# A change to a kernel

A Trainium2 kernel in Tile. Each change is traced through the code before it is run; then its result is given, and at the end why.

## The inputs

From the reference program:

~~~python
D_MODEL = 1024
BATCH = 1
SEQ = 512
DEPTH = 1
GRID_W = 64
CTX_LEN = 256
EPS = 1e-6
N_MOD = 6
SSD_HEADS = 16
SSD_HEAD_DIM = 64
SSD_INNER = SSD_HEADS * SSD_HEAD_DIM
SSD_GROUPS = 2
SSD_REP = SSD_HEADS // SSD_GROUPS
SSD_STATE = 128
SSD_CONV = 5
SSD_CHUNK = 128
SSD_XBC = SSD_INNER + 2 * SSD_GROUPS * SSD_STATE
CONV_DIM = 768
CONV_WIDTH = 31
POOL_DIM = 768
POOL_WINDOWS = (2, 4, 8, 16)
POOL_GROUPS = len(POOL_WINDOWS)
POOL_GROUP_DIM = POOL_DIM // POOL_GROUPS
POOL_OUT_DIM = D_MODEL // POOL_GROUPS
N_BRANCH = 3
FFN_HIDDEN = -(-(8 * D_MODEL) // (3 * 256)) * 256
IN_WIDTHS = (SSD_INNER, SSD_XBC, 2 * SSD_HEADS, 2 * CONV_DIM, POOL_DIM, N_BRANCH * D_MODEL)
IN_DIM = sum(IN_WIDTHS)
SPLIT_POINTS = tuple(int(v) for v in np.cumsum(IN_WIDTHS)[:-1])
kernel_name = 'hybrid_ssd_conformer_pool_dit_block'
_first_inputs = setup_inputs
~~~

## The kernel

This version passes the check below. Parts that the changes do not touch are left out, as marked.

~~~python
from collections import deque
from contextlib import ExitStack, contextmanager
import concourse.bass as bass
import concourse.tile as tile
from concourse import mybir
from concourse._compat import with_exitstack
F32 = mybir.dt.float32
F32R = mybir.dt.float32r
AF = mybir.ActivationFunctionType
ALU = mybir.AluOpType
P = 128
T = 512
TC = 256
KT = 8
EPS = 1e-6
NFF = 22
PLAIN_HEAD = 3
PLAIN_TAIL = 1
NW = 8
NM = 3
GATES_BEFORE_LN = 5
WOUT_HALVED = 3
CONV_STEPS_EARLY = (30, 18)
CONV_STEPS_XBC = (0, 0, 0, 1, 1, 1, 2, 2, 2, 2, 2, 2)
TAILS_KEPT_XBC = (1, 1, 1, 1, 1, 0, 0, 0, 0, 0, 0, 0)
I_CV, I_PL, I_XBC, I_Z, I_G1, I_G0 = 0, 12, 26, 38, 46, 54
VEC_FIELDS = [
# ... lines 28 to 30 left out
    ("final_g", 8),
    ("conv_b", 12),
    ("conv_w", 60),
    ("dw_b", 6),
    ("dw_w", 186),
    ("ln_g", 6),
    ("ln_b", 6),
    ("pool_s", 8),
    ("ssd_g", 8),
    ("rowmask", 4),
]
VEC_OFF = {}
_o = 0
for _n, _w in VEC_FIELDS:
    VEC_OFF[_n] = _o
    _o += _w
NVEC = _o
@with_exitstack
def hybrid_block(ctx, tc, x, cx, cck, cc, wad, wada, vec, prm, cst, inv, onehot, win, wdt, wcv, wpl, wso, wout, wgu, wdn, out):
    nc = tc.nc
    class Ordered:
        def __init__(self, engine):
            self.engine = engine
        def __getattr__(self, name):
            op = getattr(self.engine, name)
            return lambda *a, **k: tc.keep_in_program_order(op(*a, **k))
    V, S, PE = (Ordered(e) for e in (nc.vector, nc.scalar, nc.tensor))
    per = ctx.enter_context(tc.tile_pool(name="per", bufs=1))
    psum = ctx.enter_context(tc.tile_pool(name="psum", bufs=1, space=bass.MemoryType.PSUM))
    dram = ctx.enter_context(tc.tile_pool(name="dram", bufs=1, space=bass.MemoryType.DRAM))
    uid = [0]
    def nm(s):
        uid[0] += 1
        return f"{s}_{uid[0]}"
    def pt(pool, shape, tag, bufs, dt=F32):
        return pool.tile(shape, dt, tag=tag, name=nm(tag), bufs=bufs)
    def mmp():
        return pt(psum, [P, T], "mm", 3)
    def psp():
        return pt(psum, [P, T], "ps", 4)
    def tmp():
        return pt(per, [P, T], "tmp", 4)
    vec_t = per.tile([P, NVEC], F32, tag="vec", name="vec_t")
    def vc(field, i, n=1):
        o = VEC_OFF[field] + i
        return vec_t[:, o : o + n]
    ident = per.tile([P, P], F32, tag="ident", name="ident")
    inv_t = per.tile([P, 6, 8], F32, tag="inv", name="inv_t")
    prm_t = per.tile([P, 80], F32, tag="prm", name="prm_t")
    junk = per.tile([P, 1], F32, tag="junk", name="junk")
    mean = per.tile([P, P], F32, tag="mean", name="mean")
    V.memset(mean, 1.0 / 1024)
    eps_t = per.tile([P, 1], F32, tag="eps", name="eps_t")
    V.memset(eps_t, EPS)
    mod_l = per.tile([P, 48], F32, tag="modl", name="mod_l")
    mod_c = per.tile([P, 16], F32, tag="modc", name="mod_c")
    m1_l = per.tile([P, 8], F32, tag="m1l", name="m1_l")
    m1_c = per.tile([P, 8], F32, tag="m1c", name="m1_c")
    m2_l = per.tile([P, 8], F32, tag="m2l", name="m2_l")
    neg = per.tile([P, 22], F32, tag="neg", name="neg")
    lng_n, ssg_n, fin_n = neg[:, 0:6], neg[:, 6:14], neg[:, 14:22]
    def load_raw(src, n):
        raw = pt(per, [P, 1024], "wr", 3)
        nc.sync.dma_start(raw[:, :n], src)
        return raw
    def load_unit(src, n=1024, urgent=True):
        raw = load_raw(src, n)
        hi = pt(per, [P, 1024], "whi", 3, F32R)
        lo = pt(per, [P, 1024], "wlo", 3, F32R)
        with tc.high_priority():
            S.copy(hi[:, :n], raw[:, :n])
            if urgent:
                V.tensor_tensor(lo[:, :n], raw[:, :n], hi[:, :n], ALU.subtract)
        if not urgent:
            V.tensor_tensor(lo[:, :n], raw[:, :n], hi[:, :n], ALU.subtract)
        return hi, lo
    def split(dst_hi, dst_lo, src):
        S.copy(dst_hi, src)
        V.tensor_tensor(dst_lo, src, dst_hi, ALU.subtract)
    def mm3(o, w, col, rhs, first, last):
        hi, lo = w
        rh, rl = rhs
        PE.matmul(o, hi[:, col : col + P], rh, start=first, stop=False)
        PE.matmul(o, hi[:, col : col + P], rl, start=False, stop=False)
        PE.matmul(o, lo[:, col : col + P], rh, start=False, stop=last)
    def rnorm(ms, n, r, k=1.0, alloc=tmp):
        y0 = alloc()[:, :n]
        S.activation(y0, ms, AF.Abs_reciprocal_sqrt, bias=eps_t, scale=k)
        a = alloc()[:, :n]
        V.tensor_tensor(a, y0, y0, ALU.mult)
        V.scalar_tensor_tensor(a, ms, EPS / k, a, ALU.add, ALU.mult)
        V.scalar_tensor_tensor(r, a, 3.0 / k, y0, ALU.subtract, ALU.mult)
    def sq_acc(acc, src, first, n, q=None):
        if first:
            S.activation(acc[:, :n], src, AF.Square)
        else:
            q = (tmp() if q is None else q)[:, :n]
            S.activation(q, src, AF.Square)
            V.tensor_tensor(acc[:, :n], acc[:, :n], q, ALU.add)
    ph1 = ExitStack()
    f1 = ph1.enter_context(tc.tile_pool(name="f1", bufs=1))
    def slot_a(dt=F32):
        return pt(f1, [P, 2, T], "A", 3, dt)
    def slot_w(dt=F32, shape=None):
        return pt(f1, shape or [P, T], "W", NW, dt)
    def slot_m(dt=F32, shape=None):
        return pt(f1, shape or [P, T], "M", NM, dt)
    def slot_h(shape, dt=F32):
        return pt(f1, shape, "H", 2, dt)
    def slot_c(dt=F32):
        return pt(f1, [P, 1024], "C5", 4, dt)
    def slot_x(shape):
        return pt(per, shape, "X", 1)
    hh = []
    for t in range(KT):
        hh.append((pt(per, [P, T], "hh", 8, F32R), pt(per, [P, T], "hl", 8, F32R)))
    cck_t = per.tile([P, 48], F32, tag="cck", name="cck_t")
    cct = per.tile([P, KT, 32], F32, tag="cct", name="cct")
# ... lines 149 to 152 left out
    def norm_sum(tiles, n):
        acc = pt(per, [P, T], "sum", 1)
        for t, xt in enumerate(tiles):
            sq_acc(acc, xt, t == 0, n)
        ms = psp()[:, :n]
        PE.matmul(ms, mean, acc[:, :n], start=True, stop=True)
        r = acc[:, :n]
        rnorm(ms, n, r)
        return r
    def make_h(xt, r, m1, s1, hi, lo):
        V.scalar_tensor_tensor(xt, xt, m1, r, ALU.mult, ALU.mult)
        S.activation(xt, xt, AF.Identity, bias=s1)
        split(hi, lo, xt)
    xraw = slot_x([P, 2, KT, 256])
    raws = {}
    def ada_load(i):
        raws[i] = xraw[:, i // 2 % 2] if i % 2 == 0 else slot_h([P, KT, 256])
        nc.sync.dma_start(raws[i], wad[i])
    def first_load(u):
        pre.append((load_raw(win[u], 1024), mmp()))
    keep_warm = pt(psum, [P, 4, P], "y", 1)
    def warm(n):
        for i in range(n):
            PE.matmul(keep_warm[:, i % 4, :], mean, mean, start=True, stop=True)
    def ada_mm(i):
        raw = raws[i]
        o = psp()[:, 0:256]
        for k in range(KT):
            g = slice(32 * (k % 4), 32 * (k % 4) + 32)
            PE.matmul(o[g, :], cct[:, k, :], raw[:, k, :], start=k < 4, stop=k >= 4)
        sb = slot_m()[:, 0:256]
        S.copy(sb, o)
        return sb
    def ada_out(i, sb):
        tp = psp()
        for q in range(2):
            PE.matmul(tp[:, 2 * q : 2 * q + 2], sb[:, q * P : (q + 1) * P], sel[:, 0:2], start=True, stop=True)
        t3 = tp[:, 0:4].rearrange("p (q c) -> p q c", c=2)
        bi = 8 * (1 - i % 2) + i // 2 * 2
        V.tensor_tensor(mod_l[:, bi : bi + 2], t3[:, :, 0], vc("b_ada", bi, 2), ALU.add)
        nc.vector.tensor_tensor(mod_c[:, bi : bi + 2], t3[:, :, 1], vc("b_ada", bi, 2), ALU.add)
        if i % 2 == 0:
            hs = slice(i, i + 2)
            V.scalar_tensor_tensor(m1_l[:, hs], mod_l[:, bi : bi + 2], 1.0, vc("norm1_g", i, 2), ALU.add, ALU.mult)
            V.tensor_scalar(m1_l[:, hs], m1_l[:, hs], -0.5, None, ALU.mult)
    def first(us, ks):
        for u in us:
            for k in ks:
                mm3(pre[u][1], pre[u][0], k * P, hh[k], k == 0, k == KT - 1)
    def first_split(u):
        hi, lo = pt(per, [P, 1024], "whi", 3, F32R), pt(per, [P, 1024], "wlo", 3, F32R)
        split(hi, lo, pre[u][0])
        pre[u] = (hi, lo), pre[u][1]
    def h_scale(*ts):
        for t in ts:
            V.scalar_tensor_tensor(xs[t], xs[t], m1_l[:, t : t + 1], r, ALU.mult, ALU.mult)
    def h_shift(*ts):
        for t in ts:
            s1 = mod_l[:, t : t + 1]
            S.activation(hh[t][0], xs[t], AF.Identity, bias=s1)
        for t in ts:
            s1 = mod_l[:, t : t + 1]
            V.scalar_tensor_tensor(hh[t][1], xs[t], s1, hh[t][0], ALU.add, ALU.subtract)
    def h_full(*ts):
        for t in ts:
            S.activation(xs[t], xs[t], AF.Identity, bias=mod_l[:, t : t + 1])
    def dt_mm(ks, o, h):
        for k in ks:
            g = slice(32 * (k % 4), 32 * (k % 4) + 32)
            hk = h[k] if isinstance(h, list) else h[:, k, :]
            PE.matmul(o[g, :], wdt_t[:, 32 * k : 32 * k + 32], hk, start=k < 4, stop=k >= 4)
# ... lines 224 to 247 left out
    PE.matmul(ms, mean, acc, start=True, stop=True)
# ... lines 249 to 288 left out
    V, S, PE = nc.vector, nc.scalar, nc.tensor
# ... lines 290 to 298 left out
    def drain(gen):
        for _ in gen:
            pass
    @contextmanager
    def later(n):
        keep = tc.cur_priority
        tc.cur_priority = keep + n
        yield
        tc.cur_priority = keep
    def win_tile(i, bank=mmp):
        if pre:
            return pre.pop(0)
        w = load_unit(win[i])
        o = bank()
        for k in range(KT):
            mm3(o, w, k * P, hh[k], k == 0, k == KT - 1)
        return o
    mrg = dram.tile([P, KT, 2, T], F32, name="mrg")
    gat = dram.tile([P, KT, 2, T], F32, name="gat")
    zd = dram.tile([P, KT, T], F32, name="zd")
    yd = dram.tile([P, KT, T], F32, name="yd")
    ud = dram.tile([P, 6, T], F32, name="ud")
    ltd = dram.tile([2, P, T], F32, name="ltd")
    def spill_tile(i, dst, silu):
        o = win_tile(i)
        sp = tmp()
        if silu:
            S.activation(sp, o, AF.Silu)
        else:
            S.copy(sp, o)
        nc.sync.dma_start(dst, sp)
    acc_cv = [slot_a() for _ in range(3)]
    def acv(j):
        return acc_cv[j // 2][:, j % 2, :]
    def conv31(j):
        pads, accs = [], []
        for e in range(2):
            i = 2 * j + e
            flat = pt(f1, [P, 711], "U", 2)
            pad = flat.rearrange("p (r w) -> p r w", w=79)
            nc.gpsimd.memset(pad[:, :, 0:15], 0.0)
            nc.sync.dma_start(pad[:, 0:8, 15:79], ud[:, i, :].rearrange("p (r w) -> p r w", w=64))
            def tap(k, flat=flat):
                return flat[:, k : k + 632].rearrange("p (r w) -> p r w", w=79)[:, :, 0:64]
            acc = acv(i).rearrange("p (r w) -> p r w", w=64)
# ... lines 344 to 352 left out
    convs = deque()
    def conv_steps(n, ins=None):
        with ExitStack() as st:
            st.enter_context(later(100000))
            if ins is not None:
                st.enter_context(tc.issue_after(ins.ins))
            while n and convs:
                if next(convs[0], 0) == 0:
                    convs.popleft()
                else:
                    n -= 1
    def slot_u():
        return pt(f1, [P, 711], "U", 2)[:, 0:T]
# ... lines 366 to 371 left out
        PE.matmul(mu, mean, acc, start=True, stop=True)
# ... lines 373 to 376 left out
        PE.matmul(var, mean, acc, start=True, stop=True)
# ... lines 378 to 381 left out
    def glu_pair(j):
        for i in (2 * j, 2 * j + 1):
            ob = win_tile(I_CV + 2 * i)
            sg = tmp()
            S.activation(sg, ob, AF.Sigmoid)
            oa = win_tile(I_CV + 2 * i + 1)
            V.tensor_tensor(sg, oa, sg, ALU.mult)
            nc.sync.dma_start(ud[:, i, :], sg)
        convs.append(conv31(j))
    xc = slot_x([P, 4, 1024])
    def pool_tile(i, o, res):
# ... lines 393 to 401 left out
        d3 = dst.rearrange("p (r w) -> p r w", w=64)
        def shift_add(r0, r1, d):
            V.tensor_tensor(pad[:, r0:r1, :], pad[:, r0:r1, :], pad[:, r0 + d : r1 + d, :], ALU.add)
        def put(sl, src):
            n = sl.stop - sl.start
            V.tensor_tensor(d3[sl], src, inv_t[sl, i, :].unsqueeze(2).to_broadcast([n, 8, 64]), ALU.mult)
# ... lines 408 to 436 left out
        hi, lo = p[:, 0:T], p[:, T : 2 * T]
# ... lines 438 to 440 left out
    def ctx_norm():
        x3 = xc[:, 0:2, :].rearrange("p a (t n) -> p (a t) n", n=TC)
        nc.sync.dma_start(x3, cx)
        xs_c = [x3[:, t, :] for t in range(KT)]
        r = norm_sum(xs_c, TC)
        hq = [slot_h([P, 4, 2, TC], F32R) for _ in range(2)]
        for t in range(KT):
            h = hq[t // 4][:, t % 4]
            make_h(xs_c[t], r, m1_c[:, t : t + 1], mod_c[:, t : t + 1], h[:, 0, :], h[:, 1, :])
            hc.append((h[:, 0, :], h[:, 1, :]))
    def pool_all():
        plp, waiting = [], []
        def run_pooled():
            f, m, sg = waiting.pop(0)
            f(m, sg)
        for half in range(2):
            for i in range(3 * half, 3 * half + 3):
                pool_tile(i, win_tile(I_PL + 7 * half + i - 3 * half), plp)
                if waiting:
                    run_pooled()
            praw = load_raw(wpl[half], 1024)
            pw = []
            for e in range(2):
                hi, lo = slot_w(F32R), slot_w(F32R)
                split(hi, lo, praw[:, e * T : (e + 1) * T])
                pw.append((hi, lo))
            def pooled(m, sg, pw=pw):
                oy = psp()
                for q, kt in enumerate(((0, 1), (1, 2), (3, 4), (4, 5))[m // 2]):
                    col = q * 256 + (m % 2) * P
                    mm3(oy, pw[(m // 2) % 2], col, plp[kt], q == 0, q == 1)
                gp = tmp()
                V.scalar_tensor_tensor(gp, oy, vc("pool_s", m), sg, ALU.mult, ALU.mult)
                nc.sync.dma_start(mrg[:, m, 0, :], gp)
            for m in range(4 * half, 4 * half + 4):
                o = win_tile(I_PL + 7 * half + 3 + m - 4 * half)
                sg = tmp()
                S.activation(sg, o, AF.Sigmoid)
                waiting.append((pooled, m, sg))
                if len(waiting) > 1:
                    run_pooled()
        run_pooled()
# ... lines 483 to 491 left out
    conv_steps(CONV_STEPS_EARLY[1])
    oc = psp()[:, :TC]
    dt_mm(range(KT), oc, xc[:, 0:2, :].rearrange("p a (t n) -> p (a t) n", n=TC))
    dts = f1.tile([P, 6, 32], F32, tag="dts", name="dts")
    dte = f1.tile([P, 14, 32], F32, tag="dte", name="dte")
    wdec = f1.tile([P, 6, 32], F32, tag="wdec", name="wdec")
    tri = slot_w(shape=[P, 4, P])
    nc.sync.dma_start(tri, cst[:, 1:5, :])
    u_inc, l_inc, s_gt, s_lt = (tri[:, i, :] for i in range(4))
    misc = slot_w()
    dta = misc[:, 0:192].rearrange("p (d z h) -> p d z h", d=2, h=16)
    lnd = misc[:, 192:320].rearrange("p (d z h) -> p d z h", d=2, h=16)
    ea = misc[:, 320:352]
    ones = misc[:, 384:512]
    V.memset(ones, 1.0)
    lt = [f1.tile([P, T], F32R, tag=f"lt{d}", name=f"lt{d}") for d in range(2)]
    rt = f1.tile([P, T], F32R, tag="rt", name="rt")
    rs = f1.tile([P, T], F32, tag="rs", name="rs")
    msk = f1.tile([P, P], mybir.dt.int32, tag="msk", name="msk")
    nc.sync.dma_start(rs, onehot)
    V.tensor_copy(msk, s_gt)
    def dt_all():
        n = 192
        dtrc = slot_w()[:, :TC]
        S.copy(dtrc, oc)
        pst = psp()
        for z in range(6):
            src = dtr[:, z * P : (z + 1) * P] if z < 4 else dtrc[:, (z - 4) * P : (z - 3) * P]
            PE.matmul(pst[:, z * 32 : (z + 1) * 32], src, sel, start=True, stop=True)
        v = slot_w()[:, :n]
        V.tensor_tensor(
            v.rearrange("p (z c) -> p z c", c=32),
            pst[:, :n].rearrange("p (z c) -> p z c", c=32),
            prm_t[:, 0:32].unsqueeze(1).to_broadcast([P, 6, 32]),
            ALU.add,
        )
        e = slot_w()[:, :n]
        V.scalar_tensor_tensor(e, v, -1.0, v, ALU.mult, ALU.max)
        S.activation(e, e, AF.Exp, scale=-1.0)
# ... lines 531 to 534 left out
        V.tensor_tensor(e, e, q, ALU.mult)
        t2 = slot_w()[:, :n]
        V.tensor_tensor(t2, e, e, ALU.mult)
        V.tensor_scalar(q, t2, 1.0 / 19, None, ALU.mult)
        for c in (17, 15, 13, 11, 9, 7, 5, 3):
            V.scalar_tensor_tensor(q, q, 1.0 / c, t2, ALU.add, ALU.mult)
        V.scalar_tensor_tensor(q, q, 1.0, e, ALU.add, ALU.mult)
        V.tensor_scalar(v, v, 0.0, None, ALU.max)
        V.scalar_tensor_tensor(dts.rearrange("p z c -> p (z c)"), q, 2.0, v, ALU.mult, ALU.add)
        d4 = dts.rearrange("p z (d h) -> p d z h", d=2)
        ea4 = ea.rearrange("p (d h) -> p d h", d=2)
        for d in range(2):
            V.scalar_tensor_tensor(
                dta[:, d], d4[:, d], -1.0, ea4[:, d].unsqueeze(1).to_broadcast([P, 6, 16]), ALU.mult, ALU.mult
            )
            V.tensor_scalar(lnd[:, d], d4[:, d, 0:4], 1e-37, None, ALU.max)
        lflat = misc[:, 192:320]
        S.activation(lflat, lflat, AF.Ln)
        V.tensor_scalar(lflat, lflat, -1.0, None, ALU.mult)
        pc = psp()
        p3 = pc[:, :448].rearrange("p (z c) -> p z c", c=32)
        for d, (inc, st) in enumerate(((u_inc, s_gt), (l_inc, s_lt))):
            hs = slice(16 * d, 16 * d + 16)
            PE.matmul(p3[:, 0:4, hs], inc, dta[:, d, 0:4], start=True, stop=True)
            PE.matmul(p3[:, 4:10, hs], st, dta[:, d], start=True, stop=False)
            PE.matmul(p3[:, 8 + d, hs], ones, dta[:, d, 5 - d], start=False, stop=True)
        PE.matmul(
            p3[:, 10:14, :].rearrange("p z (d h) -> p z d h", d=2),
            ones,
            dta[:, :, 0:4].rearrange("p d z h -> p z d h"),
            start=True,
            stop=True,
        )
        S.activation(dte.rearrange("p z c -> p (z c)"), pc[:, :448], AF.Exp)
        V.tensor_tensor(wdec, dts, dte[:, 4:10, :], ALU.mult)
        for d, inc in enumerate((u_inc, l_inc)):
            pads = []
            for src in (dta, lnd):
                ap = slot_m(shape=[P, 4, P])
                nc.gpsimd.memset(ap, 0.0)
                ap5 = ap.rearrange("p z (u j) -> p (z u) j", j=32)
                s5 = src[:, d, 0:4, :].rearrange("p z (u j) -> p (z u) j", j=4)
                V.tensor_copy(ap5[:, :, 0:4], s5)
                V.tensor_copy(ap5[:, :, 4:8], s5)
                pads.append(ap)
            pl = psp()
            for flat in (True, False):
                for z in range(4):
                    zs = slice(z * P, (z + 1) * P)
                    if flat:
                        PE.matmul(pl[:, zs], pads[0][:, z, :], inc, start=z == 0, stop=z == 3)
                    else:
                        PE.matmul(pl[:, zs], pads[1][:, z, :], ident, start=False, stop=z == 3, skip_group_check=True)
                hi = slot_w(F32R)
                lo = slot_w(F32R)
                S.copy(hi, pl)
                V.tensor_tensor(lo, pl, hi, ALU.subtract)
                if flat:
                    hm = slot_w()
                    S.activation(hm, hi, AF.Identity, scale=vc("rowmask", 0))
                    V.scalar_tensor_tensor(hm, lo, vc("rowmask", 1), hm, ALU.mult, ALU.add)
                    nc.sync.dma_start(ltd[d], hm)
                else:
                    hm = slot_w()
                    S.activation(hm, hi, AF.Identity, bias=vc("rowmask", 2 + d), scale=vc("rowmask", 0))
                    V.scalar_tensor_tensor(lt[d], lo, vc("rowmask", 1), hm, ALU.mult, ALU.add)
    dt_all()
    glu_pair(2)
    pool_all()
    bt = f1.tile([P, 2, T], F32, tag="bt", name="bt")
    ct = f1.tile([P, 2, T], F32, tag="ct", name="ct")
    btok = f1.tile([P, 4, 2, P], F32, tag="btok", name="btok")
    btokc = slot_w(shape=[P, 2, 2, P])
    xtok = slot_x([P, 4, 1024])
    pinit = f1.tile([P, 2, 1024], F32, tag="pinit", name="pinit")
    mark = [V.tensor_copy(junk, eps_t)]
    def conv5(i, pad, n):
        a = slot_c()
        S.activation(a[:, 0:n], pad[:, 0:n], AF.Identity, bias=vc("conv_b", i), scale=vc("conv_w", i * 5))
        for k in range(1, 5):
            tap = V.scalar_tensor_tensor(
                a[:, 0:n], pad[:, k : n + k], vc("conv_w", i * 5 + k), a[:, 0:n], ALU.mult, ALU.add
            )
            mark.append(tap)
        return a
# ... lines 620 to 686 left out
    msq = f1.tile([P, 2, T], F32, tag="msq", name="msq")
    def ssd_gen(g):
        gs = slice(g * 512, (g + 1) * 512)
        prun = slot_h([P, 4, 512])
        def h3(ap):
            return ap.rearrange("p (h c) -> p h c", c=64)
        def bc(ap):
            return ap.unsqueeze(2).to_broadcast([P, 8, 64])
        def heads(d):
            return slice(16 * d + 8 * g, 16 * d + 8 * g + 8)
        def step(d, z, src, dst):
            xw = slot_w()
            V.tensor_tensor(h3(xw), h3(xtok[:, z, gs]), bc(wdec[:, z, heads(d)]), ALU.mult)
            sp = psp()
            PE.matmul(sp, btok[:, z, g, :], xw, start=True, stop=True)
            V.tensor_tensor(h3(dst), h3(src), bc(dte[:, 10 + z, heads(d)]), ALU.mult)
            V.tensor_tensor(dst, dst, sp, ALU.add)
        pb = {3: pinit[:, 1, gs]}
        for z in (3, 2, 1):
            pb[z - 1] = prun[:, z - 1, :]
            step(1, z, pb[z], pb[z - 1])
        yield
        pf = pinit[:, 0, gs]
        for z in range(4):
            zs = slice(z * P, (z + 1) * P)
            zc = slot_w(shape=[P, 4, P])
            nc.sync.dma_start(zc, zd[:, 4 * g : 4 * g + 4, zs])
            for d in range(2):
                for uu in (2 * g, 2 * g + 1):
                    r0 = 32 * uu + 8 + 2 * d
                    nc.sync.dma_start(
                        rs[r0 : r0 + 2, :].rearrange("i (j l) -> i j l", l=P),
                        ltd[d, 32 * uu : 32 * uu + 8, zs].rearrange("(i j) l -> i j l", i=2),
                    )
            hs = slice(64 * g, 64 * g + 64)
            S.copy(rt[hs, :], rs[hs, :])
            cb = psp()
            PE.matmul(cb[:, :P], bt[:, g, zs], ct[:, g, zs], start=True, stop=True)
            cbs = pt(f1, [P, P], "cbs", 1)
            S.copy(cbs, cb[:, :P])
            cbd = pt(f1, [P, 16], "cbd", 2)
            junk = pt(f1, [P, P], "cbj", 1)
            V.tensor_tensor_reduce(junk, cbs, ident, 1.0, 0.0, ALU.mult, ALU.add, cbd[:, 8:9])
            V.scalar_tensor_tensor(
                cbd[:, 0:8], dts[:, z, heads(1)], cbd[:, 8:9], prm_t[:, 64 + 8 * g : 72 + 8 * g], ALU.mult, ALU.add
            )
            xd = slot_w()
            nc.gpsimd.tensor_tensor(h3(xd), h3(xtok[:, z, gs]), bc(cbd[:, 0:8]), ALU.mult)
            v = slot_w()
            yo = psp()
            PE.matmul(yo, ct[:, g, zs], pf, start=True, stop=True)
            V.tensor_tensor(h3(v), h3(yo), bc(dte[:, z, heads(0)]), ALU.mult)
            v2 = slot_w()
            yo = psp()
            PE.matmul(yo, ct[:, g, zs], pb[z], start=True, stop=True)
            V.tensor_tensor(h3(v2), h3(yo), bc(dte[:, z, heads(1)]), ALU.mult)
            V.tensor_tensor(v, v, xd, ALU.add)
            V.tensor_tensor(v, v, v2, ALU.add)
            if z < 3:
                dst = prun[:, 3, :] if z % 2 == 0 else pinit[:, 0, gs]
                step(0, z, pf, dst)
                pf = dst
            y = pt(psum, [P, 4, P], "y", 1)
            for q in range(4):
                PE.matmul(
                    y[:, q, :], v[:, q * P : (q + 1) * P], ident, start=q == 0, stop=False, is_transpose=True
                )
            dps = [[], []]
            for d in range(2):
                for u in range(2):
                    rows = slice(64 * g + 32 * u, 64 * g + 32 * u + 32)
                    dps[u].append(psp())
                    PE.matmul(dps[u][d], lt[d][rows, zs], rt[rows, :], start=True, stop=True)
            for u in range(2):
                dp = dps[u]
                d3 = [q.rearrange("p (j l) -> p j l", l=P) for q in dp]
                V.copy_predicated(d3[0], msk.unsqueeze(1).to_broadcast([P, 4, P]), d3[1])
                wt = slot_m(shape=[P, 4, P])
                S.activation(wt.rearrange("p j l -> p (j l)"), dp[0], AF.Exp)
                V.tensor_tensor(wt, wt, cbs.unsqueeze(1).to_broadcast([P, 4, P]), ALU.mult)
                for j in range(4):
                    hg = 4 * u + j
                    ps = slice(64 * (hg % 2), 64 * (hg % 2) + 64)
                    PE.matmul(
                        y[ps, hg // 2, :],
                        xtok[:, z, g * 512 + hg * 64 : g * 512 + hg * 64 + 64],
                        wt[:, j, :],
                        start=False,
                        stop=hg > 5,
                    )
            V.tensor_tensor(zc, y, zc, ALU.mult)
            sq = slot_w(shape=[P, 4, P])
            S.activation(sq, zc, AF.Square)
            V.tensor_tensor(sq[:, 0:2, :], sq[:, 0:2, :], sq[:, 2:4, :], ALU.add)
            V.tensor_tensor(sq[:, 0, :], sq[:, 0, :], sq[:, 1, :], ALU.add)
            ms = psp()
            PE.matmul(ms[:, :P], mean, sq[:, 0, :], start=True, stop=True)
            S.copy(msq[:, g, zs], ms[:, :P])
            nc.sync.dma_start(yd[:, 4 * g : 4 * g + 4, zs], zc)
            yield
    silb = [None]
    def load_sil(t):
        nc.sync.dma_start(t, cc[0:1, :].to_broadcast([P, 1024]))
        tc.keep_in_program_order(S.activation(t, t, AF.Silu))
        silb[0] = t
# ... lines 792 to 794 left out
    def ada(n=1):
        for _ in range(n):
            if not adas:
                return
            chunk, t = adas.popleft()
            raw = load_raw(wada[(chunk - 2) * 8 + t], 1024)
            i = chunk * 8 + t
            V.tensor_tensor_reduce(
                raw, raw, silb[0], 1.0, vc("b_ada", i), ALU.mult, ALU.add, mod_l[:, i : i + 1]
            )
# ... lines 805 to 811 left out
    def gate_tiles(ms):
        for m in ms:
            spill_tile(I_G1 + m, gat[:, m, 1, :], False)
            ada(1)
            spill_tile(I_G0 + m, gat[:, m, 0, :], False)
            ada(1)
# ... lines 818 to 854 left out
        hi, lo = pt(per, [P, T], "hh", 8, F32R), pt(per, [P, T], "hl", 8, F32R)
# ... lines 856 to 882 left out
    def project(o, ws, rhs, sl):
        n = sum(kn for _, kn in ws)
        q = 0
        for w, kn in ws:
            for k in range(kn):
                mm3(o[:, sl], w, k * P, tuple(a[:, sl] for a in rhs[q]), q == 0, q == n - 1)
                q += 1
    def residual(m, o, gate, base, sl, q, ms=None):
        V.scalar_tensor_tensor(x1[:, m, sl], o[:, sl], gate, base[:, sl], ALU.mult, ALU.add)
        if ms is None:
            sq_acc(acc[:, sl], x1[:, m, sl], m == 0, sl.stop - sl.start, q)
        else:
            S.activation(q[:, sl], x1[:, m, sl], AF.Square)
            PE.matmul(ms, mean, q[:, sl], start=False, stop=True)
    def rms_head(sl):
        ms = psp()[:, : sl.stop - sl.start]
        PE.matmul(ms, mean, acc[:, sl], start=True, stop=False)
        return ms
    def rms_tail(ms, sl):
        rnorm(ms, sl.stop - sl.start, acc[:, sl])
    def wout_tile(m):
        if m % 2 == 0:
            xp.append(slot_a())
            nc.sync.dma_start(xp[-1], x[:, m : m + 2, :])
        return load_unit(wout[m]), mmp()
# ... lines 908 to 912 left out
    def prescale(m, sl):
        if m % 2 == 0 and sl.start == 0:
            up.append(slot_c())
        u = up[m // 2][:, (m % 2) * T : (m % 2 + 1) * T]
        S.activation(u[:, sl], x1[:, m, sl], AF.Copy, scale=m2_l[:, m : m + 1])
# ... lines 918 to 932 left out
    def h2_half(ms, sl):
        rms_tail(ms, sl)
        for t in range(KT):
            u = up[t // 2][:, (t % 2) * T : (t % 2 + 1) * T][:, sl]
            s1 = mod_l[:, 24 + t : 25 + t]
            V.tensor_tensor(u, u, acc[:, sl], ALU.mult)
            S.activation(h2[t][0][:, sl], u, AF.Identity, bias=s1)
            V.scalar_tensor_tensor(h2[t][1][:, sl], u, s1, h2[t][0][:, sl], ALU.add, ALU.subtract)
# ... lines 941 to 950 left out
    f2 = ctx.enter_context(tc.tile_pool(name="f2", bufs=1))
    def ffn_unit(u):
        w = load_unit(wgu[u // 2, :, (u % 2) * 1024 : (u % 2 + 1) * 1024], urgent=u > 2)
        return w, mmp() if u > 2 else psp()
# ... lines 955 to 960 left out
        for (_, lo), o in first:
# ... lines 962 to 964 left out
    def plain(u):
        if u < 3:
            return first[u][1]
        w, o = ffn_unit(u)
        project(o, [(w, KT)], h2, whole[0])
        return o
    def gated(up, sg):
        h = pt(f2, [P, T], "hid", NFF)
        V.tensor_tensor(h, up, sg, ALU.mult)
        hid.append(h)
    def plain_pair(i):
        sg = tmp()
        S.activation(sg, plain(2 * i), AF.Silu)
        gated(plain(2 * i + 1), sg)
    H = T // 2
    left, right = slice(0, H), slice(H, T)
    def half_tiles(k0, sl):
        return [tuple(a[:, sl] for a in h2[k0 + k]) for k in range(4)]
    def quad(tag, bufs, dt=F32):
        return pt(f2, [P, 4, H], tag, bufs, dt)
# ... lines 985 to 991 left out
        def put(dst, fn):
            for q in range(2):
                V.tensor_tensor(dst[:, 2 * q : 2 * q + 2, :], *fn(q), ALU.subtract)
            hi, lo = quad("T", 8, F32R), quad("T", 8, F32R)
            split(hi, lo, dst)
            made.append([(hi[:, k, :], lo[:, k, :]) for k in range(4)])
            return dst
# ... lines 999 to 1003 left out
    def fast_pair(i):
        g, u = (load_raw(wgu[i, :, e * 1024 : (e + 1) * 1024], 1024) for e in range(2))
        c = slice(0, T), slice(T, 2 * T)
        sa, sb = pt(f2, [P, 2 * T], "S", 2), pt(f2, [P, 2 * T], "S", 2)
        def parts(src, n, tag=None):
            if tag is None:
                hi, lo = pt(per, [P, 1024], "whi", 3, F32R), pt(per, [P, 1024], "wlo", 3, F32R)
            else:
                hi, lo = pt(f2, [P, 1024], "shi", 4, F32R), pt(f2, [P, 1024], "slo", 4, F32R)
            split(hi[:, :n], lo[:, :n], src)
            return hi, lo
# ... lines 1015 to 1020 left out
        wt = parts(sb, 1024, 1)
# ... lines 1022 to 1024 left out
        def product(o, w, base, rhs, first):
            for k in range(4):
                cs = slice(base + k * P, base + (k + 1) * P)
                for n, (x, y) in enumerate(((w[0], 0), (w[0], 1), (w[1], 0))):
                    PE.matmul(
                        o[:, left], x[:, cs], rhs[k][y],
                        start=first and k + n == 0, stop=k == 3 and n == 2, skip_group_check=True,
                    )
        def p1():
            product(b1, wa, 0, x11, True)
            with tc.high_priority():
                S.copy(gt[:, left], b1[:, left])
        def p7():
            product(b2, ws, 0, d3, True)
            with tc.high_priority():
                S.copy(ut[:, right], b2[:, left])
        def p6():
            product(b1, ws, T, d2, False)
            with tc.high_priority():
                S.copy(ut[:, left], b1[:, left])
        def p2():
            product(b3, wa, T, x21, True)
            with tc.high_priority():
                V.tensor_tensor(gt[:, left], gt[:, left], b3[:, left], ALU.add)
                S.activation(gt[:, left], gt[:, left], AF.Silu)
        def p5():
            product(b1, wt, 0, d1, False)
            with tc.high_priority():
                V.tensor_tensor(ut[:, right], ut[:, right], b1[:, left], ALU.add)
        def p4():
            product(b2, wu, 0, d4, False)
            with tc.high_priority():
                V.tensor_tensor(ut[:, left], ut[:, left], b2[:, left], ALU.add)
        def p3():
            product(b1, wt, T, x22, False)
            with tc.high_priority():
                S.activation(gt[:, right], b1[:, left], AF.Silu)
                gated(ut, gt)
# ... lines 1063 to 1065 left out
    d3, d1, d2, d4 = token_sums()
# ... lines 1067 to 1069 left out
    load_sil(f2.tile([P, 1024], F32, tag="sil", name="sil_f"))
# ... lines 1071 to 1083 left out
    hs = []
# ... lines 1085 to 1116 left out
def _layout(inputs):
    import numpy as np
    f = {k: np.asarray(v) for k, v in inputs.items()}
    def ch(v):
        v = np.asarray(v).reshape(-1, P)
        return v.T
    def act(a):
        return np.ascontiguousarray(a.T.reshape(-1, P, a.shape[0]).transpose(1, 0, 2))
    def tiles(w):
        k, n = w.shape
        t = w.reshape(k // P, P, n // P, P).transpose(2, 1, 0, 3)
        return np.ascontiguousarray(t.reshape(n // P, P, k))
    d = {}
    d["x"] = act(f["x"][0])
    d["cx"] = act(f["ctx"][0])
    cck = np.stack([f["c"][0], f["c_ctx"]], axis=1).reshape(KT, P, 2).transpose(1, 0, 2).reshape(P, 16)
    sel = (np.arange(P)[:, None] % 32 == np.arange(32)[None, :]).astype(np.float32)
    d["cck"] = np.ascontiguousarray(np.concatenate([cck, sel], axis=1))
    wa = f["w_ada"][0][:, :2048].reshape(KT, P, 2, 4, 256).transpose(3, 2, 1, 0, 4)[:, ::-1]
    d["wad"] = np.ascontiguousarray(wa).reshape(8, P, KT, 256)
    d["cc"] = np.ascontiguousarray(np.stack([f["c"][0], f["c_ctx"]]))
    d["wada"] = np.ascontiguousarray(f["w_ada"][0][:, 2048:].T.reshape(32, P, 1024))
    k = np.arange(P)
    rowmask = np.zeros((P, 4), np.float32)
    rowmask[:, 0] = (k % 32) < 4
    rowmask[:, 1] = ((k % 32) >= 4) & ((k % 32) < 8)
    rowmask[:, 2] = ((k % 32) >= 8) & ((k % 32) < 10)
    rowmask[:, 3] = ((k % 32) >= 10) & ((k % 32) < 12)
    cw = f["ssd_conv_w"][0].reshape(5, 12, P).transpose(2, 1, 0).reshape(P, 60)
    dw = f["cv_dw_w"][0].reshape(31, 6, P).transpose(2, 1, 0).reshape(P, 186)
    cols = [
        ch(f["b_ada"]), ch(f["norm1_g"]), ch(f["norm2_g"]), ch(f["final_g"]), ch(f["ssd_conv_b"]), cw,
        ch(f["cv_dw_b"]), dw, ch(f["cv_ln_g"]), ch(f["cv_ln_b"]), ch(f["pool_scale"]), ch(f["ssd_norm_g"]), rowmask,
    ]
    d["vec"] = np.ascontiguousarray(np.concatenate(cols, axis=1))
    row = np.concatenate([f["ssd_dt_bias"].reshape(-1), f["ssd_a_log"].reshape(-1), f["ssd_d"].reshape(-1)])
    d["prm"] = np.ascontiguousarray(np.broadcast_to(row, (P, 80)))
    kk, ll = k[:, None], k[None, :]
    d["cst"] = np.ascontiguousarray(
        np.stack([kk == ll, kk <= ll, kk >= ll, kk > ll, kk < ll], axis=1).astype(np.float32)
    )
    pos = np.arange(8)
    inv = np.zeros((P, 6, 8), np.float32)
    for i in range(6):
        for half in range(2):
            w = (2, 4, 8, 16)[(i * P + half * 64) // 192]
            lo = w // 2
            cnt = np.clip(pos - lo + w, 0, 8) - np.clip(pos - lo, 0, 8)
            inv[half * 64 : half * 64 + 64, i, :] = np.float32(1.0) / cnt.astype(np.float32)
    d["inv"] = inv
    oh = np.zeros((P, 4, P), np.float32)
    for u in range(4):
        for j in range(4):
            oh[32 * u + j, j, :] = -1.0
            oh[32 * u + 4 + j, j, :] = -1.0
    d["onehot"] = oh.reshape(P, 512)
    wt = f["w_in"][0]
    cv = 2592
    order = []
    for i in range(6):
        order += [cv + 768 + i * P, cv + i * P]
    for half in range(2):
        order += [4128 + i * P for i in range(3 * half, 3 * half + 3)]
        order += [4896 + 2048 + i * P for i in range(4 * half, 4 * half + 4)]
    order += [1024 + i * P for i in (8, 9, 10, 11, 0, 1, 2, 3, 4, 5, 6, 7)]
    order += [i * P for i in range(8)]
    order += [4896 + 1024 + i * P for i in range(8)]
    order += [4896 + i * P for i in range(8)]
    win = np.empty((len(order), P, 1024), np.float32)
    for i, o in enumerate(order):
        win[i] = wt[:, o : o + P].reshape(8, P, P).transpose(1, 0, 2).reshape(P, 1024)
    d["win"] = win
    d["wdt"] = np.ascontiguousarray(wt[:, 2560:2592].reshape(8, P, 32).transpose(1, 0, 2).reshape(P, 256))
    d["wcv"] = tiles(f["cv_w_out"][0])
    pw = f["pool_w"][0]
    wpl = np.zeros((2, P, 4, 256), np.float32)
    for g in range(4):
        full = np.zeros((2, P, 256), np.float32)
        if g % 2 == 0:
            full.reshape(256, 256)[:192] = pw[g]
        else:
            full.reshape(256, 256)[64:] = pw[g]
        for q in range(2):
            wpl[g // 2, :, (g % 2) * 2 + q, :] = full[q]
    d["wpl"] = wpl.reshape(2, P, 1024)
    d["wso"] = tiles(f["ssd_w_out"][0])
    d["wout"] = tiles(f["w_out"][0])
    d["wgu"] = np.ascontiguousarray(np.concatenate([tiles(f["ffn_w_gate"][0]), tiles(f["ffn_w_up"][0])], axis=2))
    d["wdn"] = tiles(f["ffn_w_down"][0])
    return d
_ORDER = [
    "x", "cx", "cck", "cc", "wad", "wada", "vec", "prm", "cst", "inv", "onehot", "win", "wdt", "wcv", "wpl", "wso", "wout", "wgu", "wdn",
]
def kernel(**inputs):
    import numpy as np
    import concourse.bacc as bacc
    from concourse.bass_utils import run_bass_kernel_spmd
    d = _layout(inputs)
    nc = bacc.Bacc("TRN2", target_bir_lowering=False, num_devices=1, dynamic_dma_scratch_size=1024)
    arrays, args = {}, []
    for name in _ORDER:
        a = np.ascontiguousarray(d[name])
        arrays[f"in_{name}_dram"] = a
        args.append(
            nc.dram_tensor(f"in_{name}_dram", a.shape, mybir.dt.from_np(a.dtype), kind="ExternalInput").ap()
        )
    args.append(nc.dram_tensor("out_0_dram", (P, KT, T), F32, kind="ExternalOutput").ap())
    with tile.TileContext(nc) as tc:
        hybrid_block(tc, *args)
    r = run_bass_kernel_spmd(nc, [arrays], core_ids=[0])
    o = np.asarray(r.results[0]["out_0_dram"])
    return np.ascontiguousarray(o.transpose(2, 1, 0).reshape(1, T, 1024))
~~~

## The check

Each version is built for the chip and then run in the instruction-level simulator with its race detector on. The run must end, and the outputs must be finite and agree with the reference within bounds. A version can fail by a data race, a semaphore race, a deadlock, NaN or inf, wrong values, a read of memory that it has not written, or a refusal by the build. The simulator fills memory that was never written with NaN and refuses most reads of bytes that still belong to an earlier tile. Tile gives a tile its slot at its first write; tiles of one tag take their slots in the order in which the code first writes them, while other ready work may be reordered; a deadlock over slots is found when the kernel is built.

## Change 1, to the kernel above

~~~diff
--- before.py
+++ after.py
@@ -37,7 +37,6 @@
     ("ln_b", 6),
     ("pool_s", 8),
     ("ssd_g", 8),
-    ("rowmask", 4),
 ]
 VEC_OFF = {}
 _o = 0
@@ -46,7 +45,7 @@
     _o += _w
 NVEC = _o
 @with_exitstack
-def hybrid_block(ctx, tc, x, cx, cck, cc, wad, wada, vec, prm, cst, inv, onehot, win, wdt, wcv, wpl, wso, wout, wgu, wdn, out):
+def hybrid_block(ctx, tc, x, cx, cck, cc, wad, wada, vec, prm, cst, inv, win, wdt, wcv, wpl, wso, wout, wgu, wdn, out):
     nc = tc.nc
     class Ordered:
         def __init__(self, engine):
@@ -318,7 +317,7 @@
     zd = dram.tile([P, KT, T], F32, name="zd")
     yd = dram.tile([P, KT, T], F32, name="yd")
     ud = dram.tile([P, 6, T], F32, name="ud")
-    ltd = dram.tile([2, P, T], F32, name="ltd")
+    cumd = dram.tile([2, 4, 16, P], F32, name="cumd")
     def spill_tile(i, dst, silu):
         o = win_tile(i)
         sp = tmp()
@@ -504,11 +503,8 @@
     ea = misc[:, 320:352]
     ones = misc[:, 384:512]
     V.memset(ones, 1.0)
-    lt = [f1.tile([P, T], F32R, tag=f"lt{d}", name=f"lt{d}") for d in range(2)]
-    rt = f1.tile([P, T], F32R, tag="rt", name="rt")
-    rs = f1.tile([P, T], F32, tag="rs", name="rs")
+    sbias = f1.tile([P, 4, 32], F32, tag="sbias", name="sbias")
     msk = f1.tile([P, P], mybir.dt.int32, tag="msk", name="msk")
-    nc.sync.dma_start(rs, onehot)
     V.tensor_copy(msk, s_gt)
     def dt_all():
         n = 192
@@ -550,7 +546,6 @@
             V.tensor_scalar(lnd[:, d], d4[:, d, 0:4], 1e-37, None, ALU.max)
         lflat = misc[:, 192:320]
         S.activation(lflat, lflat, AF.Ln)
-        V.tensor_scalar(lflat, lflat, -1.0, None, ALU.mult)
         pc = psp()
         p3 = pc[:, :448].rearrange("p (z c) -> p z c", c=32)
         for d, (inc, st) in enumerate(((u_inc, s_gt), (l_inc, s_lt))):
@@ -568,36 +563,14 @@
         S.activation(dte.rearrange("p z c -> p (z c)"), pc[:, :448], AF.Exp)
         V.tensor_tensor(wdec, dts, dte[:, 4:10, :], ALU.mult)
         for d, inc in enumerate((u_inc, l_inc)):
-            pads = []
-            for src in (dta, lnd):
-                ap = slot_m(shape=[P, 4, P])
-                nc.gpsimd.memset(ap, 0.0)
-                ap5 = ap.rearrange("p z (u j) -> p (z u) j", j=32)
-                s5 = src[:, d, 0:4, :].rearrange("p z (u j) -> p (z u) j", j=4)
-                V.tensor_copy(ap5[:, :, 0:4], s5)
-                V.tensor_copy(ap5[:, :, 4:8], s5)
-                pads.append(ap)
-            pl = psp()
-            for flat in (True, False):
-                for z in range(4):
-                    zs = slice(z * P, (z + 1) * P)
-                    if flat:
-                        PE.matmul(pl[:, zs], pads[0][:, z, :], inc, start=z == 0, stop=z == 3)
-                    else:
-                        PE.matmul(pl[:, zs], pads[1][:, z, :], ident, start=False, stop=z == 3, skip_group_check=True)
-                hi = slot_w(F32R)
-                lo = slot_w(F32R)
-                S.copy(hi, pl)
-                V.tensor_tensor(lo, pl, hi, ALU.subtract)
-                if flat:
-                    hm = slot_w()
-                    S.activation(hm, hi, AF.Identity, scale=vc("rowmask", 0))
-                    V.scalar_tensor_tensor(hm, lo, vc("rowmask", 1), hm, ALU.mult, ALU.add)
-                    nc.sync.dma_start(ltd[d], hm)
-                else:
-                    hm = slot_w()
-                    S.activation(hm, hi, AF.Identity, bias=vc("rowmask", 2 + d), scale=vc("rowmask", 0))
-                    V.scalar_tensor_tensor(lt[d], lo, vc("rowmask", 1), hm, ALU.mult, ALU.add)
+            hs = slice(16 * d, 16 * d + 16)
+            V.tensor_tensor(sbias[:, :, hs], lnd[:, d], p3[:, 0:4, hs], ALU.subtract)
+            pl = psp()[0:16, :]
+            for z in range(4):
+                PE.matmul(pl[:, z * P : (z + 1) * P], dta[:, d, z, :], inc, start=z == 0, stop=z == 3)
+            row = slot_w()[0:16, :]
+            S.copy(row, pl)
+            nc.sync.dma_start(cumd[d].rearrange("z h l -> h z l"), row.rearrange("h (z l) -> h z l", l=P))
     dt_all()
     glu_pair(2)
     pool_all()
@@ -711,15 +684,13 @@
             zs = slice(z * P, (z + 1) * P)
             zc = slot_w(shape=[P, 4, P])
             nc.sync.dma_start(zc, zd[:, 4 * g : 4 * g + 4, zs])
+            dec = []
             for d in range(2):
-                for uu in (2 * g, 2 * g + 1):
-                    r0 = 32 * uu + 8 + 2 * d
-                    nc.sync.dma_start(
-                        rs[r0 : r0 + 2, :].rearrange("i (j l) -> i j l", l=P),
-                        ltd[d, 32 * uu : 32 * uu + 8, zs].rearrange("(i j) l -> i j l", i=2),
-                    )
-            hs = slice(64 * g, 64 * g + 64)
-            S.copy(rt[hs, :], rs[hs, :])
+                dec.append(pt(f1, [P, 8, P], "E", 4))
+                nc.sync.dma_start(
+                    dec[d].rearrange("p h l -> p (h l)"),
+                    cumd[d : d + 1, z, 8 * g : 8 * g + 8, :].rearrange("d h l -> d (h l)").to_broadcast([P, 1024]),
+                )
             cb = psp()
             PE.matmul(cb[:, :P], bt[:, g, zs], ct[:, g, zs], start=True, stop=True)
             cbs = pt(f1, [P, P], "cbs", 1)
@@ -751,29 +722,21 @@
                 PE.matmul(
                     y[:, q, :], v[:, q * P : (q + 1) * P], ident, start=q == 0, stop=False, is_transpose=True
                 )
-            dps = [[], []]
             for d in range(2):
-                for u in range(2):
-                    rows = slice(64 * g + 32 * u, 64 * g + 32 * u + 32)
-                    dps[u].append(psp())
-                    PE.matmul(dps[u][d], lt[d][rows, zs], rt[rows, :], start=True, stop=True)
-            for u in range(2):
-                dp = dps[u]
-                d3 = [q.rearrange("p (j l) -> p j l", l=P) for q in dp]
-                V.copy_predicated(d3[0], msk.unsqueeze(1).to_broadcast([P, 4, P]), d3[1])
-                wt = slot_m(shape=[P, 4, P])
-                S.activation(wt.rearrange("p j l -> p (j l)"), dp[0], AF.Exp)
-                V.tensor_tensor(wt, wt, cbs.unsqueeze(1).to_broadcast([P, 4, P]), ALU.mult)
-                for j in range(4):
-                    hg = 4 * u + j
-                    ps = slice(64 * (hg % 2), 64 * (hg % 2) + 64)
-                    PE.matmul(
-                        y[ps, hg // 2, :],
-                        xtok[:, z, g * 512 + hg * 64 : g * 512 + hg * 64 + 64],
-                        wt[:, j, :],
-                        start=False,
-                        stop=hg > 5,
-                    )
+                for j in range(8):
+                    c = 16 * d + 8 * g + j
+                    S.activation(dec[d][:, j, :], dec[d][:, j, :], AF.Exp, bias=sbias[:, z, c : c + 1])
+            wt = dec[0]
+            V.copy_predicated(wt, msk.unsqueeze(1).to_broadcast([P, 8, P]), dec[1])
+            V.tensor_tensor(wt, wt, cbs.unsqueeze(1).to_broadcast([P, 8, P]), ALU.mult)
+            for j in range(8):
+                PE.matmul(
+                    y[64 * (j % 2) : 64 * (j % 2) + 64, j // 2, :],
+                    xtok[:, z, g * 512 + j * 64 : g * 512 + j * 64 + 64],
+                    wt[:, j, :],
+                    start=False,
+                    stop=j > 5,
+                )
             V.tensor_tensor(zc, y, zc, ALU.mult)
             sq = slot_w(shape=[P, 4, P])
             S.activation(sq, zc, AF.Square)
@@ -1137,16 +1100,11 @@
     d["cc"] = np.ascontiguousarray(np.stack([f["c"][0], f["c_ctx"]]))
     d["wada"] = np.ascontiguousarray(f["w_ada"][0][:, 2048:].T.reshape(32, P, 1024))
     k = np.arange(P)
-    rowmask = np.zeros((P, 4), np.float32)
-    rowmask[:, 0] = (k % 32) < 4
-    rowmask[:, 1] = ((k % 32) >= 4) & ((k % 32) < 8)
-    rowmask[:, 2] = ((k % 32) >= 8) & ((k % 32) < 10)
-    rowmask[:, 3] = ((k % 32) >= 10) & ((k % 32) < 12)
     cw = f["ssd_conv_w"][0].reshape(5, 12, P).transpose(2, 1, 0).reshape(P, 60)
     dw = f["cv_dw_w"][0].reshape(31, 6, P).transpose(2, 1, 0).reshape(P, 186)
     cols = [
         ch(f["b_ada"]), ch(f["norm1_g"]), ch(f["norm2_g"]), ch(f["final_g"]), ch(f["ssd_conv_b"]), cw,
-        ch(f["cv_dw_b"]), dw, ch(f["cv_ln_g"]), ch(f["cv_ln_b"]), ch(f["pool_scale"]), ch(f["ssd_norm_g"]), rowmask,
+        ch(f["cv_dw_b"]), dw, ch(f["cv_ln_g"]), ch(f["cv_ln_b"]), ch(f["pool_scale"]), ch(f["ssd_norm_g"]),
     ]
     d["vec"] = np.ascontiguousarray(np.concatenate(cols, axis=1))
     row = np.concatenate([f["ssd_dt_bias"].reshape(-1), f["ssd_a_log"].reshape(-1), f["ssd_d"].reshape(-1)])
@@ -1164,12 +1122,6 @@
             cnt = np.clip(pos - lo + w, 0, 8) - np.clip(pos - lo, 0, 8)
             inv[half * 64 : half * 64 + 64, i, :] = np.float32(1.0) / cnt.astype(np.float32)
     d["inv"] = inv
-    oh = np.zeros((P, 4, P), np.float32)
-    for u in range(4):
-        for j in range(4):
-            oh[32 * u + j, j, :] = -1.0
-            oh[32 * u + 4 + j, j, :] = -1.0
-    d["onehot"] = oh.reshape(P, 512)
     wt = f["w_in"][0]
     cv = 2592
     order = []
@@ -1205,7 +1157,7 @@
     d["wdn"] = tiles(f["ffn_w_down"][0])
     return d
 _ORDER = [
-    "x", "cx", "cck", "cc", "wad", "wada", "vec", "prm", "cst", "inv", "onehot", "win", "wdt", "wcv", "wpl", "wso", "wout", "wgu", "wdn",
+    "x", "cx", "cck", "cc", "wad", "wada", "vec", "prm", "cst", "inv", "win", "wdt", "wcv", "wpl", "wso", "wout", "wgu", "wdn",
 ]
 def kernel(**inputs):
     import numpy as np
~~~

### Trace

1. The hunks in order.
 - `VEC_FIELDS`, `cols`, `_layout`: the last field `rowmask` goes, 4 columns fewer.
 - Signature, `_ORDER`: `onehot` goes.
 - DRAM tile `ltd` [2,128,512] becomes `cumd` [2,4,16,128].
 - `lt0`, `lt1`, `rt`, `rs` go; `sbias` [P,4,32] arrives in f1.
 - `dt_all`: the negation of `lnd` goes; the pads (tag M), `pl`, `hi`/`lo`, `hm` (tag W) are replaced by `sbias`, a 16-partition `pl` and `row`.
 - `ssd_gen`, loads: the `rs`/`rt` rows are replaced by two "E" tiles [P,8,P], bufs 4, read by broadcast from `cumd`.
 - `ssd_gen`, weights: four `psp` products and select-then-Exp become 16 Exps with `sbias`, then the select, then the product with `cbs`.

2. Arguments and vector offsets. `rowmask` was last in `VEC_FIELDS` and last in `cols`, so no other offset moves. `NVEC` goes from 368 to 364 with both sides shortened. `_ORDER` loses `onehot` exactly where the signature loses it, between `inv` and `win`. The positional `args` stay aligned.

3. The mathematics of `sbias`. `dta` is -dt·A. `PE.matmul(p3[:, 0:4, hs], inc, dta[:, d, 0:4], ...)` gives on partition s the sum over k of inc[k,s]·dta[k]. For d=0 that is the prefix over k<=s; for d=1, with `l_inc`, the suffix over k>=s. Now `sbias = lnd - p3`, and `lnd` is +ln(dt), since the multiplication by -1 is gone. So sbias = ln dt[s] - cum[s], the right sign for an Exp bias. Shapes: `lnd[:, d]` is [P,4,16], `p3[:, 0:4, hs]` [P,4,16], `sbias[:, :, hs]` [P,4,16]. One input is PSUM and one SBUF, which keeps the Trainium skill's limit (PSUM page) of one PSUM tensor input for a VectorE instruction.

4. Is `pc` still alive when d=1 reads it? `pc` is a `psp` tile, tag "ps", 4 banks. Later allocations in the loop are one `pl` per d, each freed by its `S.copy`. Three banks suffice, and the read belongs to `pc`'s accessors, so its release follows it.

5. `pl` by hand. Stationary `dta[:, d, z, :]` is [128,16], moving `inc` [128,128], output 16 partitions by 128 columns at z·128. z=0 has start and clears the written bits of the whole bank on quadrant 0. z=1,2,3 have no start, find their columns clear, and overwrite; the Trainium skill's PSUM page states that rule. The columns are disjoint: 0..127, 128..255, 256..383, 384..511. Each receives the inclusive sum cum[h,l]. `S.copy(row, pl)` reads only partitions 0..15, all written.

6. The store. `row` is [16,4,128] as h,z,l; `cumd[d].rearrange("z h l -> h z l")` is [16,4,128]. d=0 and d=1 fill all of `cumd`. The load for (d,z,g) takes heads 8g..8g+7, 1024 contiguous floats, as one row broadcast to 128 partitions. For d=1, z=3, g=1 the slice is [1,8,128], heads 8..15, in bounds. `cumd` is a DRAM tile, so the write-to-read edge is Tile's, completion semaphore included.

7. The weights. `dec[d][s,j,l] = exp(cum[j,l] + sbias[s,z,c])`, c = 16d+8g+j. The first c is 0 and the last 16+8+7=31, inside 32. `msk` is `s_gt`, kk>ll, so s>l takes dec[1]: exp(suffix[l]-suffix[s])·dt1, exponent of the decay not positive. s<=l keeps dec[0]: exp(prefix[l]-prefix[s])·dt0. On the diagonal dec[0] is dt0, and the backward diagonal is still carried by `cbd[:, 0:8]`, which the change does not touch. Multiplication by `cbs` [s,l] broadcast over j then gives the same weights.

8. Can the discarded halves do harm? For s>l, dec[0] holds exp of a positive sum, up to 127 steps of dt·A, and may become inf once the sum passes about 88. The old order selected before Exp; the new order does not. The bounds of `dt` and `A` depend on inputs not shown. Does inf reach a product? `V.copy_predicated(wt, msk..., dec[1])` replaces every dec[0] element with s>l by assignment, not by a multiplication with a mask. Every dec[1] element with s<=l is never taken. The multiplication by `cbs` comes afterwards. No inf reaches `wt` past the select. Only a check on intermediate results would see it; the stated check names the outputs. This remains a residual risk.

9. Matmuls into `y`. j=0..7 address `y[64*(j%2).., j//2, :]`, xtok columns g·512+64j, `wt[:, j, :]`: identical to hg=4u+j before. j=7 gives partitions 64..127, block 3. stop is j=6,7 as before. The four transposes into `y` with start at q==0 are unchanged and come first.

10. Slots of tag E. Each z writes dec[0], dec[1] by DMA, so four slots cover two trips. Trip 0 takes two slots, trip 1 the other two, trip 2 needs two of them back. dec[1] is freed after the select, dec[0] after the eighth matmul of trip 0. Does trip 0 wait on anything of trip 2? Its inputs, among them `cumd`, `zd`, `xtok`, `pf`, `pb` and W tiles, are all written earlier in code order than trip 2. No cycle. Tag W loses many tiles in `dt_all` (nine per d become one) and tag M loses all its tiles there and in `ssd_gen`; `ada_mm` still uses M. Tag "ps" loses four banks per trip.

11. Removed names. No printed line still reads `rt`, `rs`, `lt`, `ltd` or the `hs` that sliced `rt`; `hs` in `dt_all` is assigned again before its use. `dt_all` is left out in part, but its printed tail shows the whole new loop.

12. Space. Growth is E 16,384 + sbias 512, minus lt/rt/rs 8,192: +8,704 bytes per partition. Printed tags of `per`: tmp 8,192, wr/whi/wlo 36,864, X 16,384, hh/hl 32,768, sum 2,048, small ones about 4,750: about 101,000. Printed f1: A 12,288, W 16,384, M 6,144, H 16,384, C5 16,384, U about 5,700, dts/dte/wdec 3,328, sbias/msk 1,024, bt/ct/btok 12,288, pinit 8,192, msq 4,096, cbs/cbd/cbj 1,152, E 16,384: about 119,750. The sum is near 220,750. The Trainium skill's SBUF page gives 224 KiB, 229,376 bytes, less a 16 KiB scratch. The old sum, about 212,050, is just below that remainder of about 208 KiB and the new one above it, but the carveout is smaller with `dynamic_dma_scratch_size=1024`. If that is 1,024 bytes, 228,352 remain, about 7,600 to spare over these two pools. Tiles on unprinted lines with tags of their own would take from that. The total cannot be completed; it fits on printed tags with little margin.

13. Engine legality. The Exps run in place on SBUF with a [P,1] fp32 bias at partition 0. The select has SBUF operands from partition 0 and an int32 mask with a step of 0 over j. All vector inputs start in one quadrant.

14. Weighing. No fault is established. The riskiest new access is the Exp over the unselected triangle, closed by the `copy_predicated` that overwrites before `wt` meets `cbs`. Next is the extra 8.7 KB of SBUF, which the printed tags allow. The forecast is a pass, with space and a strict check on intermediate inf as the remaining doubts.

Verdict before the run: it passes the check (chance of passing: 69 in 100).

### Result

The version produced NaN or inf.

~~~text
NonfiniteError: dt.float32@E_609_3945_set:[[1024, 128], [1, 128]]_acted has 6993 nonfinite elements, 42.681884765625%
~~~

## Trying a fix

Step 8 found this. The message's `[[1024, 128], [1, 128]]` is one head's [128, 128] slice of an "E" tile written by the new Exp; 6993 of 16384 elements are 42.68 percent, below the 8128 of a strict triangle. The select must come before Exp.

~~~diff
--- before.py
+++ after.py
@@ -724,9 +724,10 @@
                 )
             for d in range(2):
-                for j in range(8):
-                    c = 16 * d + 8 * g + j
-                    S.activation(dec[d][:, j, :], dec[d][:, j, :], AF.Exp, bias=sbias[:, z, c : c + 1])
+                V.tensor_tensor(
+                    dec[d], dec[d], sbias[:, z, heads(d)].unsqueeze(2).to_broadcast([P, 8, P]), ALU.add
+                )
             wt = dec[0]
             V.copy_predicated(wt, msk.unsqueeze(1).to_broadcast([P, 8, P]), dec[1])
+            S.activation(wt.rearrange("p h l -> p (h l)"), wt.rearrange("p h l -> p (h l)"), AF.Exp)
             V.tensor_tensor(wt, wt, cbs.unsqueeze(1).to_broadcast([P, 8, P]), ALU.mult)
             for j in range(8):
~~~

Both exponents stay finite through the add and the select; Exp then sees only non-positive decay sums plus ln dt. `heads(d)` covers the same eight columns as `c`, and no tile is added, so space is unchanged. The added operations use operand forms already printed. What remains is rounding from cancelling large cumulative sums, which the earlier version also met, and any value or race fault that the early stop hid. Chance of passing: 84 in 100.

The patched version passed the check.

The run confirms that with the add and the select ahead of one Exp the patched version passes; it was not run on a chip. The patch cures the overflow. It gives up the bias fused into 16 activations per trip, for two VectorE adds and one Exp. The cause's "The select must come before Exp" is too strong: a cap on the biased sum ahead of Exp would also keep it finite. No other printed place shows this slip.

## Why change 1 failed

The deciding rule is the "NaN or inf" in the check's list of failures; the message shows it applied to an intermediate tile. Before the change, `V.copy_predicated(d3[0], ...)` ahead of Exp protected these lines.

By the code a chip would not be harmed: every s>l element of dec[0] is overwritten by assignment before `cbs`, and the s<=l elements of dec[1] are never taken. The failing version was not run on a chip.

The trace in hindsight. Step 8 reached the exact place and closed it wrongly: "Only a check on intermediate results would see it; the stated check names the outputs." The check does ask that the outputs be finite, but it also lists "NaN or inf" among the failures without limiting it to outputs. The step had already seen that "The old order selected before Exp". That reversal in the diff, together with the printed signs of `dta` and `sbias`, should have decided the forecast. The sizes of dt and A are not printed, so overflow was probable, not provable. Step 14 then called it a remaining doubt. Step 8 also names the positive sum for dec[0] alone; dec[1] has one too, for s<l, and the message does not say which of the two tiles it read.

Step 12's conclusion holds up: this version's build reached simulation, so the tiles fit. Step 10 miscounts: the removed loop took six W tiles per d (`hi`, `lo`, `hm` in each of two passes), not nine. The trace named no established second fault, and the patched version's pass shows none.

To carry over. When a change moves a triangular select from before an Exp to after it, find the sign and largest size of the exponent in the discarded half. A checker that inspects an activation's result rejects an inf there even though the select later overwrites it.
